# A change to a kernel

A Trainium2 kernel in Tile. Each change is traced through the code before it is run; then its result is given, and at the end why.

## The inputs

From the reference program:

~~~python
D_MODEL = 1024
BATCH = 1
SEQ = 2048
DEPTH = 1
CHUNK = 64
N_META = 16
N_MIXERS = 4
NORM_EPS = 1e-6
S5_GROUP = 16
S5_GROUPS = D_MODEL // S5_GROUP
S5_STATE = 64
S5_DT_MIN = 1e-3
S5_DT_MAX = 1e-1
RG_WIDTH = (4 * D_MODEL // 3) // 64 * 64
RG_BLOCKS = 16
RG_BLOCK = RG_WIDTH // RG_BLOCKS
RG_CONV = 4
RG_C = 8.0
SB_HEADS = 16
SB_HEAD_DIM = D_MODEL // SB_HEADS
SB_QBLOCK = 128
HG_HEADS = 8
HG_HEAD_DIM = D_MODEL // HG_HEADS
HG_BLOCK = math.gcd(CHUNK, N_META)
D_FF = (8 * D_MODEL // 3 + 127) // 128 * 128
FFN_CONV = 3
kernel_name = 'hybrid_streaming_encoder'
_first_inputs = setup_inputs
_narrow_inputs = setup_inputs
~~~

The reference program's inputs, by name, type and shape:

~~~text
x: float32 [1, 2048, 1024]
meta_tokens: float32 [16, 1024]
norm_mix: float32 [1, 1024]
norm_ffn: float32 [1, 1024]
s5_w_in: float32 [1, 1024, 1024]
s5_lam_re: float32 [1, 64, 64]
s5_lam_im: float32 [1, 64, 64]
s5_log_dt: float32 [1, 64]
s5_b_re: float32 [1, 64, 64, 16]
s5_b_im: float32 [1, 64, 64, 16]
s5_c_re: float32 [1, 64, 16, 64]
s5_c_im: float32 [1, 64, 16, 64]
s5_d: float32 [1, 1024]
s5_w_glu: float32 [1, 1024, 2048]
rg_w_in: float32 [0, 1024, 2688]
rg_conv_w: float32 [0, 4, 1344]
rg_conv_b: float32 [0, 1344]
rg_w_a: float32 [0, 16, 84, 84]
rg_b_a: float32 [0, 1344]
rg_w_i: float32 [0, 16, 84, 84]
rg_b_i: float32 [0, 1344]
rg_lambda: float32 [0, 1344]
rg_w_out: float32 [0, 1344, 1024]
sb_w_qkv: float32 [0, 1024, 3072]
sb_q_norm: float32 [0, 64]
sb_k_norm: float32 [0, 64]
sb_w_out: float32 [0, 1024, 1024]
hg_w_in: float32 [0, 1024, 4096]
hg_gamma: float32 [1, 1024]
hg_o_norm: float32 [0, 1024]
hg_w_out: float32 [0, 1024, 1024]
ffn_w_up: float32 [1, 1024, 5632]
ffn_conv_w: float32 [1, 3, 5632]
ffn_conv_b: float32 [1, 5632]
ffn_w_down: float32 [1, 2816, 1024]
~~~

## The kernel

This version passes the check below.

~~~python
import math
from contextlib import ExitStack
import concourse.bass as bass
import concourse.tile as tile
from concourse import mybir
from concourse.masks import make_identity
from concourse._compat import with_exitstack
F16 = mybir.dt.float16
F32 = mybir.dt.float32
AF = mybir.ActivationFunctionType
ALU = mybir.AluOpType
P = 128
D = 1024
DK = 8
T = 16
NCB = 8
G = 8
FF = 2816
NF = 22
EPS = 1e-6
WS = 16.0
YS = 0.25
GS = 64.0
AS = 1.0 / 16.0
def _split(v, bits):
    m, e = math.frexp(v)
    return math.ldexp(math.floor(m * 2.0 ** bits), e - bits)
TWO_PI = 2.0 * math.pi
CW1 = _split(TWO_PI, 10)
CW2 = _split(TWO_PI - CW1, 10)
CW3 = TWO_PI - CW1 - CW2
RND = 1.5 * 2.0 ** 23
PI_IN = 3.1415925
@with_exitstack
def tile_kernel(ctx: ExitStack, tc: tile.TileContext, x, meta, norm_mix, norm_ffn, w_in, lam_re, lam_im, log_dt,
                b_re, b_im, c_re, c_im, d_skip, w_glu, w_up, conv_w, conv_b, w_down, out):
    nc = tc.nc
    V, A, PE, PO, SY = nc.vector, nc.scalar, nc.tensor, nc.gpsimd, nc.sync
    x3 = x[0].rearrange("(k t) d -> t k d", t=T)
    o3 = out[0].rearrange("(k t) d -> t k d", t=T)
    const = ctx.enter_context(tc.tile_pool(name="const", bufs=1))
    dram = ctx.enter_context(tc.tile_pool(name="dram", bufs=1, space=bass.MemoryType.DRAM))
    ident = const.tile([P, P], F32, name="ident")
    make_identity(nc, ident)
    mhalf = const.tile([P, 1], F32, name="mhalf")
    V.memset(mhalf, -0.5)
    gains = const.tile([P, 16], F32, name="gains")
    cwt = const.tile([P, 4, 44], F32, name="cwt")
    yd = dram.tile([T, P, D], F32, name="yd")
    ymd = dram.tile([P, 2, NCB], F32, name="ymd")
    h1d = dram.tile([T, P, D], F32, name="h1d")
    wud = dram.tile([44, P, DK, 2, P], F16, name="wud")
    wdd = dram.tile([NF, P, 2, D], F16, name="wdd")
    def rstd_of(pool, ss, n, nm):
        ms = pool.tile([P, 1], F32, tag="ms", name=f"ms{nm}")
        PO.tensor_scalar(ms[:n], ss[:n], 1.0 / D, EPS, op0=ALU.mult, op1=ALU.add)
        r = pool.tile([P, 1], F32, tag="rs", name=f"rs{nm}")
        PO.tensor_tensor(r[:n], ms[:n], mhalf[:n], op=ALU.pow)
        return r
    def mm3(ps, sh, sl, mh, ml, first, last):
        PE.matmul(out=ps, lhsT=sh, rhs=mh, start=first, stop=False)
        PE.matmul(out=ps, lhsT=sh, rhs=ml, start=False, stop=False)
        PE.matmul(out=ps, lhsT=sl, rhs=mh, start=False, stop=last)
    with ExitStack() as c2:
        big = c2.enter_context(tc.tile_pool(name="big", bufs=1))
        ld = c2.enter_context(tc.tile_pool(name="ld", bufs=2))
        s5 = c2.enter_context(tc.tile_pool(name="s5", bufs=1))
        ps_u = c2.enter_context(tc.tile_pool(name="ps_u", bufs=2, space=bass.MemoryType.PSUM))
        ps_v = c2.enter_context(tc.tile_pool(name="ps_v", bufs=1, space=bass.MemoryType.PSUM))
        ps_t = c2.enter_context(tc.tile_pool(name="ps_t", bufs=2, space=bass.MemoryType.PSUM))
        ps_y = c2.enter_context(tc.tile_pool(name="ps_y", bufs=2, space=bass.MemoryType.PSUM))
        hnT = [big.tile([P, DK, T, P], F16, name=f"hnT{i}") for i in range(2)]
        hmT = [big.tile([P, DK, T], F16, name=f"hmT{i}") for i in range(2)]
        def load_x(r):
            n = P if r < T else T
            xt = ld.tile([P, D], F32, tag="xt", bufs=3, name=f"xt{r}")
            SY.dma_start(out=xt[:n], in_=x3[T - 1 - r] if r < T else meta)
            return xt
        def norm_a(r, xt):
            n = P if r < T else T
            lo = ld.tile([P, D], F16, tag="lo", name=f"lo{r}")
            ss = ld.tile([P, 1], F32, tag="ss", name=f"ss{r}")
            A.activation(lo[:n], xt[:n], AF.Square, accum_out=ss[:n])
            return lo, rstd_of(ld, ss, n, f"a{r}")
        def norm_b(r, xt, lo, rs):
            n = P if r < T else T
            hi = ld.tile([P, D], F16, tag="hi", name=f"hi{r}")
            A.activation(hi[:n], xt[:n], AF.Copy, scale=rs[:n])
            V.scalar_tensor_tensor(lo[:n], xt[:n], rs[:n], hi[:n], op0=ALU.mult, op1=ALU.subtract)
            for t, s in zip(hnT if r < T else hmT, (hi, lo)):
                SY.dma_start_transpose(out=t[:, :, r, :] if r < T else t, in_=s[:n])
        NG = NCB * G
        pre = s5.tile([P, NG, T + 1], F32, name="pre")
        pim = s5.tile([P, NG, T + 1], F32, name="pim")
        coef = s5.tile([P, 4, NG], F32, name="coef")
        asc = s5.tile([P, 7, 2, 32], F32, name="asc")
        sgn = const.tile([P, 1], F32, name="sgn")
        eye = const.tile([P, T], F32, name="eye")
        ddg = s5.tile([P, 16, T], F32, name="ddg")
        def setup():
            gst = ld.tile([16, P], F32, tag="gst", bufs=1, name="gst")
            SY.dma_start(out=gst[0:8], in_=norm_mix[0].rearrange("(a p) -> a p", p=P))
            SY.dma_start(out=gst[8:16], in_=norm_ffn[0].rearrange("(a p) -> a p", p=P))
            tg = ps_t.tile([P, 512], F32, tag="t", name="tg")
            PE.transpose(out=tg[:, 0:16], in_=gst, identity=ident[:16, :16])
            V.tensor_scalar(gains, tg[:, 0:16], WS, None, op0=ALU.mult)
            zero = ld.tile([P, 7 * T], F32, tag="zero", bufs=1, name="zero")
            V.memset(zero, 0.0)
            for i in range(2):
                A.dma_start(out=kd[i].rearrange("h g x -> (h g) x")[:, 0:7 * T], in_=zero)
        def params():
            V.memset(sgn[0:64], 1.0)
            V.memset(sgn[64:128], -1.0)
            lst = ld.tile([64, 2, 2, 64], F32, tag="lst", bufs=1, name="lst")
            for i, l in enumerate((lam_re, lam_im)):
                for c in range(2):
                    A.dma_start(out=lst[:, i, c], in_=l[0])
            ldt = ld.tile([64, 1], F32, tag="ldt", bufs=1, name="ldt")
            A.dma_start(out=ldt, in_=log_dt.rearrange("a g -> g a"))
            dcol = ld.tile([P, 16], F32, tag="dcol", bufs=1, name="dcol")
            V.memset(dcol, 0.0)
            for i in range(4):
                A.dma_start(out=dcol[32 * i:32 * i + 16],
                            in_=d_skip[0].rearrange("(cb i h) -> i h cb", i=4, h=16)[i])
            def tmp(nm):
                t = ld.tile([P, NG], F32, tag=f"q_{nm}", bufs=1, name=f"q_{nm}")
                return t
            ee, mag, n, s, hs, co, abm = (tmp(v) for v in ("ee", "mag", "n", "s", "hs", "co", "abm"))
            V.memset(ee, math.e)
            dt = ld.tile([64, 1], F32, tag="dt", bufs=1, name="dt")
            yield
            PO.tensor_tensor(dt, ee[:64, 0:1], ldt, op=ALU.pow)
            yield
            zst = ld.tile([64, 2, 2, 64], F32, tag="zst", bufs=1, name="zst")
            V.tensor_scalar(zst, lst, dt, None, op0=ALU.mult)
            yield
            lam = ld.tile([P, 4, NG], F32, tag="lam", bufs=1, name="lam")
            tl = ps_t.tile([P, 4, NG], F32, tag="t", name="tl")
            for j, src in enumerate((lst, zst)):
                for i in range(2):
                    PE.transpose(out=tl[:, 2 * j + i], in_=src[:, i].rearrange("g c p -> g (c p)"),
                                 identity=ident[:64, :64])
            V.tensor_copy(lam, tl)
            lr, li, z, an = (lam[:, i] for i in range(4))
            yield
            for i in range(8):
                PO.tensor_tensor(mag[:, 8 * i:8 * i + 8], ee[:, 8 * i:8 * i + 8], z[:, 8 * i:8 * i + 8], op=ALU.pow)
                if i % 2:
                    yield
            for i in range(4):
                V.tensor_copy(eye[32 * i:32 * i + 32], ident[32 * i:32 * i + 32, 32 * i:32 * i + 16])
            V.tensor_scalar(n, an, 1.0 / TWO_PI, RND, op0=ALU.mult, op1=ALU.add)
            V.tensor_tensor(ddg, dcol.unsqueeze(2).to_broadcast([P, 16, T]),
                            eye.unsqueeze(1).to_broadcast([P, 16, T]), op=ALU.mult)
            V.tensor_scalar(n, n, -RND, None, op0=ALU.add)
            for cst in (CW1, CW2, CW3):
                V.scalar_tensor_tensor(an, n, -cst, an, op0=ALU.mult, op1=ALU.add)
            V.tensor_scalar(an, an, PI_IN, -PI_IN, op0=ALU.min, op1=ALU.max)
            yield
            A.activation(s, an, AF.Sin)
            A.activation(hs, an, AF.Sin, scale=0.5)
            den, t1, t2, cr, ci = (tmp(v) for v in ("den", "t1", "t2", "cr", "ci"))
            V.memset(pre[:, :, 0], 1.0)
            V.memset(pim[:, :, 0], 0.0)
            V.tensor_tensor(t1, lr, lr, op=ALU.mult)
            V.tensor_tensor(t2, li, li, op=ALU.mult)
            V.tensor_tensor(den, t1, t2, op=ALU.add)
            V.reciprocal(den, den)
            yield
            ar, ai = pre[:, :, 1], pim[:, :, 1]
            V.tensor_tensor(co, hs, hs, op=ALU.mult)
            V.tensor_scalar(co, co, -2.0, 1.0, op0=ALU.mult, op1=ALU.add)
            V.tensor_tensor(ai, mag, s, op=ALU.mult)
            V.tensor_tensor(ar, mag, co, op=ALU.mult)
            V.tensor_scalar(abm, ar, -1.0, None, op0=ALU.add)
            yield
            V.tensor_tensor(t1, abm, lr, op=ALU.mult)
            V.tensor_tensor(t2, ai, li, op=ALU.mult)
            V.tensor_tensor(s, ai, lr, op=ALU.mult)
            V.tensor_tensor(co, abm, li, op=ALU.mult)
            V.tensor_tensor(t1, t1, t2, op=ALU.add)
            V.tensor_tensor(s, s, co, op=ALU.subtract)
            V.tensor_tensor(cr, t1, den, op=ALU.mult)
            V.tensor_tensor(ci, s, den, op=ALU.mult)
            V.tensor_copy(coef[:, 0], cr)
            V.tensor_scalar(coef[:, 1], ci, sgn, -1.0, op0=ALU.mult, op1=ALU.mult)
            V.tensor_scalar(coef[:, 2], cr, sgn, -1.0, op0=ALU.mult, op1=ALU.mult)
            V.tensor_copy(coef[:, 3], ci)
            yield
            m = 1
            while m < T:
                a_ = slice(1, m + 1)
                b_ = slice(m + 1, 2 * m + 1)
                sh = [P, NG, m]
                cr_, ci_ = (t[:, :, m:m + 1].to_broadcast(sh) for t in (pre, pim))
                w = [s5.tile([P, 2, NG, 8], F32, tag="wit", bufs=2, name=f"pw{m}_{i}") for i in range(2)]
                w = [w[i // 2][:, i % 2] for i in range(4)]
                V.tensor_tensor(w[0][:, :, :m], pre[:, :, a_], cr_, op=ALU.mult)
                V.tensor_tensor(w[1][:, :, :m], pim[:, :, a_], ci_, op=ALU.mult)
                V.tensor_tensor(w[2][:, :, :m], pre[:, :, a_], ci_, op=ALU.mult)
                V.tensor_tensor(w[3][:, :, :m], pim[:, :, a_], cr_, op=ALU.mult)
                V.tensor_tensor(pre[:, :, b_], w[0][:, :, :m], w[1][:, :, :m], op=ALU.subtract)
                V.tensor_tensor(pim[:, :, b_], w[2][:, :, :m], w[3][:, :, :m], op=ALU.add)
                m *= 2
                yield
            ta = ps_t.tile([P, 512], F32, tag="t", name="ta")
            for i, t in enumerate((pre, pim)):
                for e in range(2):
                    PE.matmul(out=ta[64 * e:64 * e + 64, 32 * i:32 * i + 32], lhsT=ident[:, 0:64],
                              rhs=t.rearrange("p (q e) t -> p e q t", e=2)[:, e, :, T], start=True, stop=True)
            V.tensor_copy(asc[:, 0].rearrange("p a b -> p (a b)"), ta[:, 0:64])
            yield
            for l in range(6):
                r0, i0 = asc[:, l, 0], asc[:, l, 1]
                t3 = ld.tile([P, 32], F32, tag="t3", bufs=1, name=f"t3_{l}")
                t4 = ld.tile([P, 32], F32, tag="t4", bufs=1, name=f"t4_{l}")
                V.tensor_tensor(t3, r0, r0, op=ALU.mult)
                V.tensor_tensor(t4, i0, i0, op=ALU.mult)
                V.scalar_tensor_tensor(asc[:, l + 1, 1], r0, 2.0, i0, op0=ALU.mult, op1=ALU.mult)
                V.tensor_tensor(asc[:, l + 1, 0], t3, t4, op=ALU.subtract)
                if l % 2:
                    yield
        kd = [dram.tile([T, G, 23 * T], F32, name=f"kd{i}") for i in range(2)]
        ud = [dram.tile([T, P, P + 1], F32, name=f"ud{i}") for i in range(3)]
        wv = w_in[0].rearrange("(dk p) n -> p dk n", p=P)
        wt, U = {}, {}
        def load_win(cb):
            st = ld.tile([P, DK, P], F32, tag="wst", bufs=1, name=f"wst{cb}")
            SY.dma_start(out=st, in_=wv[:, :, cb * P:(cb + 1) * P])
            return st
        def split_win(cb, st):
            ws = []
            for i in range(2):
                t = ld.tile([P, DK, 16, 8], F16, tag=f"win{i}", bufs=3, name=f"win{i}_{cb}")
                ws.append(t)
            for dk in range(DK):
                src = st[:, dk].rearrange("p (g h) -> p h g", h=16)
                A.activation(ws[0][:, dk], src, AF.Copy, scale=gains[:, dk:dk + 1])
                V.scalar_tensor_tensor(ws[1][:, dk], src, gains[:, dk:dk + 1], ws[0][:, dk], op0=ALU.mult,
                                       op1=ALU.subtract)
            wt[cb] = [t.rearrange("p dk h g -> p dk (h g)") for t in ws]
        um = {}
        def emit_u_meta(cb):
            wh, wl = wt[cb]
            ps = ps_u.tile([P, T], F32, tag="u", name=f"um{cb}")
            for dk in range(DK):
                mm3(ps, wh[:, dk], wl[:, dk], hmT[0][:, dk], hmT[1][:, dk], dk == 0, dk == DK - 1)
            t = s5.tile([P, T], F32, tag="um", bufs=3, name=f"ums{cb}")
            A.activation(t, ps, AF.Copy, scale=1.0 / WS)
            um[cb] = t
        done = set()
        def emit_u(cb, q):
            wh, wl = wt[cb]
            ps = ps_u.tile([P, 4, P], F32, tag="u", name=f"u{cb}_{q}")
            for dk in range(DK):
                mm3(ps, wh[:, dk], wl[:, dk], hnT[0][:, dk, 4 * q:4 * q + 4], hnT[1][:, dk, 4 * q:4 * q + 4],
                    dk == 0, dk == DK - 1)
            us = s5.tile([P, 4, P + 1], F32, tag="us", bufs=2, name=f"us{cb}_{q}")
            A.activation(us[:, :, 1:P + 1], ps, AF.Copy, scale=1.0 / WS)
            for i in range(4):
                r = 4 * q + i
                V.tensor_copy(us[:, i, 0:1], um[cb][:, T - 1 - r:T - r])
            SY.dma_start(out=ud[cb % 3][4 * q:4 * q + 4].rearrange("r c k -> c r k"), in_=us)
            done.add((cb, q))
        def load_u(cb):
            U[cb] = s5.tile([P, 2, G, P + 1], F32, tag="U", bufs=2, name=f"U{cb}")
            for f in range(2):
                SY.dma_start(out=U[cb][:, f], in_=ud[cb % 3][8 * f:8 * f + 8].rearrange(
                    "r (h g) k -> (r h) g k", g=G))
        Win, CA, Toep, Bb, Z, S, WI, CS, KS = {}, {}, {}, {}, {}, {}, {}, {}, {}
        def load_bc(cb):
            gs = slice(G * cb, G * cb + G)
            xs = []
            for i in range(2):
                t = s5.tile([P, G, T], F32, tag=f"X{i}", name=f"X{i}_{cb}")
                for c, b in enumerate((b_re, b_im) if i == 0 else (b_im, b_re)):
                    SY.dma_start(out=t[64 * c:64 * c + 64], in_=b[0, gs].rearrange("g p h -> p g h"))
                xs.append(t)
            ct = s5.tile([P, 3, 64], F32, tag="ct", name=f"ct{cb}")
            for i, cc in enumerate((c_re, c_im, c_re)):
                SY.dma_start(out=ct[:, i], in_=cc[0, gs].rearrange("g h p -> (g h) p"))
            return xs, ct
        def gen_b(cb, xs):
            gs = slice(G * cb, G * cb + G)
            cf = [coef[:, i, gs].unsqueeze(2).to_broadcast([P, G, T]) for i in range(4)]
            bb = s5.tile([P, G + 1, T], F32, tag="bb", name=f"bb{cb}")
            bs = s5.tile([P, G, T], F32, tag="bs", name=f"bs{cb}")
            t1 = s5.tile([P, G, T], F32, tag="bt1", name=f"bt1_{cb}")
            t2 = s5.tile([P, G, T], F32, tag="bt2", name=f"bt2_{cb}")
            V.memset(bb[:, G], 0.0)
            V.tensor_tensor(t1, xs[0], cf[0], op=ALU.mult)
            V.tensor_tensor(t2, xs[1], cf[1], op=ALU.mult)
            yield
            V.tensor_tensor(bb[:, 0:G], t1, t2, op=ALU.add)
            yield
            V.tensor_tensor(t1, xs[1], cf[2], op=ALU.mult)
            V.tensor_tensor(t2, xs[0], cf[3], op=ALU.mult)
            yield
            V.tensor_tensor(bs, t1, t2, op=ALU.subtract)
            yield
            Bb[cb] = bb
            WI[cb] = []
            sh = [P, G, 8, T]
            for f in range(2):
                wit = s5.tile([P, G, 8, T], F32, tag="wit", bufs=2, name=f"wit{cb}_{f}")
                tm = s5.tile([P, G, 8, T], F32, tag="tmp", name=f"wtm{cb}_{f}")
                ts_ = slice(8 * f, 8 * f + 8)
                V.tensor_tensor(wit, pre[:, gs, ts_].unsqueeze(3).to_broadcast(sh),
                                bb[:, 0:G].unsqueeze(2).to_broadcast(sh), op=ALU.mult)
                yield
                V.tensor_tensor(tm, pim[:, gs, ts_].unsqueeze(3).to_broadcast(sh),
                                bs.unsqueeze(2).to_broadcast(sh), op=ALU.mult)
                yield
                V.tensor_tensor(wit, wit, tm, op=ALU.add)
                WI[cb].append(wit)
                yield
        def transp(cb, ct):
            win = s5.tile([P, 2, G, P], F32, tag="Win", name=f"Win{cb}")
            for f in range(2):
                for gq in range(2):
                    pt = ps_t.tile([P, 4, P], F32, tag="t", name=f"wt{cb}_{f}_{gq}")
                    for i in range(4):
                        PE.transpose(out=pt[:, i], in_=WI[cb][f][:, 4 * gq + i].rearrange("p a b -> p (a b)"),
                                     identity=ident)
                    A.copy(win[:, f, 4 * gq:4 * gq + 4], pt)
            Win[cb] = win
            pc = ps_t.tile([P, 2, P], F32, tag="t", name=f"pc{cb}")
            for i in range(2):
                PE.transpose(out=pc[:, i], in_=ct[:, i:i + 2].rearrange("p a b -> p (a b)"), identity=ident)
            cs = s5.tile([P, 2, G, T], F32, tag="cs", name=f"cs{cb}")
            A.activation(cs[:, 0].rearrange("p a b -> p (a b)"), pc[:, 0], AF.Copy, scale=sgn)
            A.activation(cs[:, 1].rearrange("p a b -> p (a b)"), pc[:, 1], AF.Copy, scale=-1.0)
            CS[cb] = cs
        def gen_c(cb):
            cs = CS[cb]
            ca = s5.tile([P, G, T + 1, T], F32, tag="CA", name=f"CA{cb}")
            sh = [P, 4, T + 1, T]
            for gh in range(2):
                g4 = slice(4 * gh, 4 * gh + 4)
                gg = slice(G * cb + 4 * gh, G * cb + 4 * gh + 4)
                tm = s5.tile([P, 4, T + 1, T], F32, tag="tmp", name=f"ctm{cb}_{gh}")
                V.tensor_tensor(ca[:, g4], pre[:, gg].unsqueeze(3).to_broadcast(sh),
                                cs[:, 0, g4].unsqueeze(2).to_broadcast(sh), op=ALU.mult)
                V.tensor_tensor(tm, pim[:, gg].unsqueeze(3).to_broadcast(sh),
                                cs[:, 1, g4].unsqueeze(2).to_broadcast(sh), op=ALU.mult)
                V.tensor_tensor(ca[:, g4], ca[:, g4], tm, op=ALU.add)
            CA[cb] = ca
        def emit_k(cb):
            ca = CA[cb]
            kp = ps_t.tile([P, 2, 256], F32, tag="t", name=f"kp{cb}")
            bf = Bb[cb].rearrange("p g h -> p (g h)")
            for b in range(2):
                for i in range(4):
                    g = 4 * b + i
                    PE.matmul(out=kp[32 * i:32 * i + 32, b], lhsT=bf[:, 16 * g:16 * g + 32],
                              rhs=ca[:, g, 0:T].rearrange("p a b -> p (a b)"), start=True, stop=True)
            ks = s5.tile([P, 2, 256], F32, tag="ks", name=f"ks{cb}")
            A.copy(ks[:, :, T:256], kp[:, :, T:256])
            V.tensor_tensor(ks[:, :, 0:T], kp[:, :, 0:T], ddg[:, 2 * cb:2 * cb + 2], op=ALU.add)
            k_ = kd[cb % 2]
            for i in range(4):
                SY.dma_start(out=k_.rearrange("h (b i) x -> i h b x", i=4)[i, :, :, 7 * T:],
                             in_=ks[32 * i:32 * i + 16])
            tp = s5.tile([P, G, 256], F32, tag="Toep", name=f"Toep{cb}")
            for r in range(8):
                SY.dma_start(out=tp[16 * r:16 * r + 16], in_=k_[:, :, 16 * r:16 * r + 256])
            Toep[cb] = tp
        def emit_v(cb):
            vp = ps_v.tile([P, 4, 2, P], F32, tag="v", name=f"vp{cb}")
            s = s5.tile([P, 4, 2, P], F32, tag="S", name=f"S{cb}")
            for q in range(4):
                for c in range(2):
                    for f in range(2):
                        for e in range(2):
                            g = 2 * q + e
                            PE.matmul(out=vp[64 * e:64 * e + 64, q, c], lhsT=Win[cb][:, f, g, 64 * c:64 * c + 64],
                                      rhs=U[cb][:, f, g, 0:P], start=(f == 0), stop=(f == 1))
                if q % 2:
                    A.copy(s[:, q - 1:q + 1].rearrange("p a b c -> p (a b c)"),
                           vp[:, q - 1:q + 1].rearrange("p a b c -> p (a b c)"))
            S[cb] = s
        def cstep(cb, l, dst, src, n, nm):
            s = S[cb]
            sh = [P, 4, 2, n]
            fr, fi = (asc[:, l, i, 4 * cb:4 * cb + 4].unsqueeze(2).unsqueeze(3).to_broadcast(sh) for i in range(2))
            ta = s5.tile([P, 4, 2, 64], F32, tag="sta", name=f"sta{nm}")
            tb = s5.tile([P, 4, 2, 64], F32, tag="stb", name=f"stb{nm}")
            V.tensor_tensor(ta[:, :, :, :n], s[:, :, :, src], fr, op=ALU.mult)
            V.tensor_tensor(tb[:, :, :, :n], s[:, :, :, src], fi, op=ALU.mult)
            yield
            V.tensor_tensor(s[:, :, :, dst], s[:, :, :, dst], ta[:, :, :, :n], op=ALU.add)
            yield
            V.tensor_tensor(s[:, :, 0, dst], s[:, :, 0, dst], tb[:, :, 1, :n], op=ALU.subtract)
            V.tensor_tensor(s[:, :, 1, dst], s[:, :, 1, dst], tb[:, :, 0, :n], op=ALU.add)
            yield
        def scan(cb):
            for l in range(3):
                st = 1 << l
                n = P // (2 * st)
                yield from cstep(cb, l, slice(2 * st - 1, P, 2 * st), slice(st - 1, P - st, 2 * st), n, f"{cb}u{l}")
            for k in range(4):
                dd = 1 << k
                n = 16 - dd
                yield from cstep(cb, 3 + k, slice(8 * dd + 7, P, 8), slice(7, P - 8 * dd, 8), n, f"{cb}k{k}")
            for l in (2, 1, 0):
                st = 1 << l
                n = P // (2 * st) - 1
                yield from cstep(cb, l, slice(3 * st - 1, P, 2 * st), slice(2 * st - 1, P - st, 2 * st), n,
                                 f"{cb}d{l}")
        def emit_z(cb):
            z = s5.tile([P, G, P], F32, tag="Z", name=f"Z{cb}")
            for c in range(2):
                for e in range(2):
                    SY.dma_start(out=z.rearrange("p (q e) k -> p e q k", e=2)[64 * c:64 * c + 64, e],
                                 in_=S[cb][64 * e:64 * e + 64, :, c])
            Z[cb] = z
        def emit_y(cb):
            u, tp, ca, z = U[cb], Toep[cb], CA[cb], Z[cb]
            mp = ps_y.tile([P, 2], F32, tag="y", name=f"mp{cb}")
            for b in range(2):
                for f in range(2):
                    c0 = 224 if f == 0 else 96
                    for i in range(4):
                        g = 4 * b + i
                        PE.matmul(out=mp[32 * i:32 * i + 32, b:b + 1], lhsT=tp[:, g, c0:c0 + 32],
                                  rhs=u[:, 1 - f, g, 0:1], start=(f == 0), stop=(f == 1))
            mf = s5.tile([P, 2], F32, tag="mf", name=f"mf{cb}")
            A.activation(mf, mp, AF.Gelu_apprx_tanh)
            SY.dma_start(out=ymd[:, :, cb], in_=mf)
            yf = s5.tile([P, T, G, T], F32, tag="yf", name=f"yf{cb}")
            for gp in range(4):
                yp = ps_y.tile([P, 2, 256], F32, tag="y", name=f"yp{cb}_{gp}")
                for i in range(2):
                    g = 2 * gp + i
                    PE.matmul(out=yp[:, i], lhsT=u[:, 1, g, 1:P + 1], rhs=tp[:, g], start=True, stop=False)
                    PE.matmul(out=yp[:, i, P:256], lhsT=u[:, 0, g, 1:P + 1], rhs=tp[:, g, 0:P], start=False, stop=False)
                    PE.matmul(out=yp[:, i], lhsT=z[:, g], rhs=ca[:, g, 1:T + 1].rearrange("p a b -> p (a b)"),
                              start=False, stop=True)
                A.activation(yf[:, :, 2 * gp:2 * gp + 2].rearrange("p t g h -> p g t h"),
                             yp.rearrange("p g (t h) -> p g t h", h=T), AF.Gelu_apprx_tanh)
            SY.dma_start(out=yd[0:T, :, cb * P:(cb + 1) * P].rearrange("t k c -> k t c"),
                         in_=yf.rearrange("p t g h -> p t (g h)"))
        def drive(*gens):
            gens = list(gens)
            while gens:
                for g in list(gens):
                    if next(g, 0) == 0:
                        gens.remove(g)
        with tc.manual_schedule():
            par = params()
            next(par)
            seq = [T] + list(range(T))
            xt, na = {}, {}
            for r in seq[:3]:
                xt[r] = load_x(r)
                if r == 0:
                    ws = {0: load_win(0)}
            setup()
            next(par)
            na[T] = norm_a(T, xt[T])
            for i, r in enumerate(seq):
                if i + 1 < len(seq):
                    r1 = seq[i + 1]
                    na[r1] = norm_a(r1, xt[r1])
                norm_b(r, xt.pop(r), *na.pop(r))
                if i + 3 < len(seq):
                    xt[seq[i + 3]] = load_x(seq[i + 3])
                if r == 0:
                    split_win(0, ws.pop(0))
                    ws[1] = load_win(1)
                    bc = load_bc(0)
                    emit_u_meta(0)
                if r == 2:
                    split_win(1, ws.pop(1))
                    ws[2] = load_win(2)
                    emit_u_meta(1)
                if r == 5:
                    split_win(2, ws.pop(2))
                    emit_u_meta(2)
                next(par, 0)
                if r % 2:
                    next(par, 0)
                if r == 13:
                    drive(par)
                    drive(gen_b(0, bc[0]))
                if r == 14:
                    transp(0, bc[1])
                for cq in {3: ((0, 0), (1, 0)), 7: ((2, 0), (0, 1), (1, 1)), 11: ((2, 1), (0, 2), (1, 2)),
                           15: ((0, 3), (1, 3))}.get(r, ()):
                    emit_u(*cq)
            ws3 = load_win(3)
            split_win(3, ws3)
            emit_u_meta(3)
            load_u(0)
            quads = [(cb, q) for cb in range(2, NCB) for q in range(4) if (cb, q) not in done]
            takes = [3, 3, 3, 3, 3, 4, 3, 0]
            wn = 4
            for p in range(NCB):
                take = quads[:takes[p]]
                quads = quads[takes[p]:]
                if p + 1 < NCB:
                    bcn = load_bc(p + 1)
                    if all((p + 1, q) in done for q in range(4)):
                        load_u(p + 1)
                if wn < NCB:
                    wsn = load_win(wn)
                emit_v(p)
                gen_c(p)
                if take:
                    emit_u(*take[0])
                emit_k(p)
                sc = scan(p)
                gb = gen_b(p + 1, bcn[0]) if p + 1 < NCB else iter(())
                drive(sc, gb)
                for cq in take[1:]:
                    emit_u(*cq)
                    if p + 1 < NCB and p + 1 not in U and all((p + 1, q) in done for q in range(4)):
                        load_u(p + 1)
                if wn < NCB:
                    split_win(wn, wsn)
                    emit_u_meta(wn)
                    wn += 1
                emit_z(p)
                if p + 1 < NCB:
                    transp(p + 1, bcn[1])
                    if p + 1 not in U:
                        load_u(p + 1)
                emit_y(p)
        cst = ld.tile([44, 4, P], F32, tag="cst", bufs=1, name="cst")
        for i in range(3):
            A.dma_start(out=cst[:, i], in_=conv_w[0, i].rearrange("(a p) -> a p", p=P))
        A.dma_start(out=cst[:, 3], in_=conv_b[0].rearrange("(a p) -> a p", p=P))
        tcv = ps_t.tile([P, 4, 44], F32, tag="t", name="tcv")
        for i in range(4):
            PE.transpose(out=tcv[:, i], in_=cst[:, i], identity=ident[:44, :44])
        V.tensor_scalar(cwt[:, 0:3], tcv[:, 0:3], 1.0 / WS, None, op0=ALU.mult)
        V.tensor_copy(cwt[:, 3], tcv[:, 3])
    act_ctx = ctx.enter_context(tc.tile_pool(name="hn2", bufs=1))
    h2T = [act_ctx.tile([P, DK, T, P], F16, name=f"h2T{i}") for i in range(2)]
    m2T = [act_ctx.tile([P, DK, T], F16, name=f"m2T{i}") for i in range(2)]
    with ExitStack() as c3:
        gw = c3.enter_context(tc.tile_pool(name="gw", bufs=1))
        gp = c3.enter_context(tc.tile_pool(name="gp", bufs=2))
        ps = c3.enter_context(tc.tile_pool(name="psg", bufs=8, space=bass.MemoryType.PSUM))
        wg = [gw.tile([P, DK, 2 * D], F16, name=f"wg{i}") for i in range(2)]
        for dk in range(DK):
            for hh in range(2):
                cs_ = slice(D * hh, D * hh + D)
                st = gp.tile([P, D], F32, tag="wst", bufs=2, name=f"gst{dk}_{hh}")
                SY.dma_start(out=st, in_=w_glu[0, dk * P:(dk + 1) * P, cs_])
                A.activation(wg[0][:, dk, cs_], st, AF.Copy, scale=GS)
                V.scalar_tensor_tensor(wg[1][:, dk, cs_], st, GS, wg[0][:, dk, cs_], op0=ALU.mult, op1=ALU.subtract)
        def glu(t):
            n = P if t < T else 2
            nt = P if t < T else 16
            yT = [gp.tile([P, DK, P], F16, tag=f"yT{i}", name=f"yT{i}_{t}") for i in range(2)]
            if t < T:
                yt = gp.tile([P, D], F32, tag="yt", bufs=1, name=f"yt{t}")
                SY.dma_start(out=yt[:n], in_=yd[t, 0:n])
                yh = [gp.tile([P, D], F16, tag=f"yh{i}", bufs=1, name=f"yh{i}_{t}") for i in range(2)]
                A.activation(yh[0][:n], yt[:n], AF.Copy, scale=YS)
                V.scalar_tensor_tensor(yh[1][:n], yt[:n], YS, yh[0][:n], op0=ALU.mult, op1=ALU.subtract)
                for i in range(2):
                    SY.dma_start_transpose(out=yT[i][:, :, 0:nt], in_=yh[i][0:nt])
            else:
                yt = gp.tile([P, 2, DK], F32, tag="yt", bufs=1, name=f"yt{t}")
                for b in range(2):
                    for tt in range(2):
                        SY.dma_start(out=yt[64 * b:64 * b + 64, tt],
                                     in_=ymd.rearrange("(i t h) b cb -> b t i h cb", t=2, h=16)[b, tt])
                ytr = yt.rearrange("p t c -> p c t")
                A.activation(yT[0][:, :, 0:2], ytr, AF.Copy, scale=YS)
                V.scalar_tensor_tensor(yT[1][:, :, 0:2], ytr, YS, yT[0][:, :, 0:2], op0=ALU.mult, op1=ALU.subtract)
            xt = gp.tile([P, D], F32, tag="x2", bufs=1, name=f"x2_{t}")
            SY.dma_start(out=xt[:n], in_=x3[t] if t < T else meta[14:16])
            pt = [ps.tile([P, 512], F32, tag="g", name=f"g{t}_{i}") for i in range(4)]
            for dk in range(DK):
                for (s, m) in ((0, 0), (0, 1), (1, 0)):
                    for o in range(4):
                        PE.matmul(out=pt[o][:n], lhsT=yT[s][:, dk, 0:n], rhs=wg[m][:, dk, 512 * o:512 * o + 512],
                                  start=(dk == 0 and s + m == 0), stop=(dk == DK - 1 and s == 1))
            sg = gp.tile([P, D], F32, tag="sg", bufs=1, name=f"sg{t}")
            h1 = gp.tile([P, D], F32, tag="h1", name=f"h1_{t}")
            for o in range(2):
                cs_ = slice(512 * o, 512 * o + 512)
                A.activation(sg[:n, cs_], pt[2 + o][:n], AF.Sigmoid, scale=1.0 / (GS * YS))
                V.scalar_tensor_tensor(sg[:n, cs_], pt[o][:n], 1.0 / (GS * YS), sg[:n, cs_], op0=ALU.mult, op1=ALU.mult)
                V.tensor_tensor(h1[:n, cs_], sg[:n, cs_], xt[:n, cs_], op=ALU.add)
            if t < T:
                SY.dma_start(out=h1d[t], in_=h1)
            ss = gp.tile([P, 1], F32, tag="ss", name=f"ss2_{t}")
            hi = gp.tile([P, D], F16, tag="hi", name=f"hi2_{t}")
            lo = gp.tile([P, D], F16, tag="lo", name=f"lo2_{t}")
            if t == T:
                V.memset(hi[0:16], 0.0)
                V.memset(lo[0:16], 0.0)
            A.activation(sg[:n], h1[:n], AF.Square, accum_out=ss[:n])
            rs = rstd_of(gp, ss, n, f"b{t}")
            A.activation(hi[:n], h1[:n], AF.Copy, scale=rs[:n])
            V.scalar_tensor_tensor(lo[:n], h1[:n], rs[:n], hi[:n], op0=ALU.mult, op1=ALU.subtract)
            for d_, s_ in zip(h2T if t < T else m2T, (hi, lo)):
                SY.dma_start_transpose(out=d_[:, :, t, :] if t < T else d_, in_=s_[:nt])
        def split_up(i):
            dk, qt = divmod(i, 4)
            w = 2 * FF // 4
            st = gp.tile([P, w], F32, tag="wus", name=f"wus{i}")
            A.dma_start(out=st, in_=w_up[0, dk * P:(dk + 1) * P, w * qt:w * qt + w])
            g = gains[:, 8 + dk:9 + dk]
            hi = gp.tile([P, w], F16, tag="wuh", name=f"wuh{i}")
            lo = gp.tile([P, w], F16, tag="wul", name=f"wul{i}")
            A.activation(hi, st, AF.Copy, scale=g)
            V.scalar_tensor_tensor(lo, st, g, hi, op0=ALU.mult, op1=ALU.subtract)
            for j, t in enumerate((hi, lo)):
                A.dma_start(out=wud[11 * qt:11 * qt + 11, :, dk, j].rearrange("c p n -> p c n"),
                            in_=t.rearrange("p (c n) -> p c n", n=P))
        def split_down(f):
            st = gp.tile([P, D], F32, tag="wus", name=f"wds{f}")
            A.dma_start(out=st, in_=w_down[0, f * P:(f + 1) * P])
            t = gp.tile([P, 2, D], F16, tag="wdh", bufs=1, name=f"wdh{f}")
            A.activation(t[:, 0], st, AF.Copy, scale=GS)
            V.scalar_tensor_tensor(t[:, 1], st, GS, t[:, 0], op0=ALU.mult, op1=ALU.subtract)
            A.dma_start(out=wdd[f], in_=t)
        glu(T)
        work = [(split_up, i) for i in range(32)] + [(split_down, i) for i in range(NF)]
        for t in range(T):
            glu(t)
            for fn, i in work[4 * t:4 * t + 4]:
                fn(i)
    fa = ctx.enter_context(tc.tile_pool(name="fa", bufs=1))
    fp = ctx.enter_context(tc.tile_pool(name="fp", bufs=2))
    ps = ctx.enter_context(tc.tile_pool(name="psf", bufs=8, space=bass.MemoryType.PSUM))
    act = [fa.tile([P, NF, T, 64], F16, name=f"act{i}") for i in range(2)]
    halo = fa.tile([P, 44, 2], F32, name="halo")
    for kb in range(2):
        for f in range(NF):
            ys = []
            for ab in range(2):
                c = f + NF * ab
                w = fp.tile([P, DK, 2, P], F16, tag=f"wu{ab}", name=f"wu{kb}_{c}")
                SY.dma_start(out=w, in_=wud[c])
                hu = fp.tile([P, 18, 64], F32, tag=f"hu{ab}", bufs=1, name=f"hu{kb}_{c}")
                if kb == 0:
                    pm = ps.tile([P, 2], F32, tag="f", name=f"pm{c}")
                    for dk in range(DK):
                        mm3(pm, w[:, dk, 0], w[:, dk, 1], m2T[0][:, dk, 0:2], m2T[1][:, dk, 0:2], dk == 0, dk == DK - 1)
                    A.copy(hu[:, 0:2, 0], pm)
                else:
                    V.tensor_copy(hu[:, 0:2, 0], halo[:, c])
                pu = []
                for hf in range(2):
                    pp = ps.tile([P, 8, 64], F32, tag="f", name=f"pu{kb}_{c}_{hf}")
                    js, ks_ = slice(8 * hf, 8 * hf + 8), slice(64 * kb, 64 * kb + 64)
                    for dk in range(DK):
                        mm3(pp, w[:, dk, 0], w[:, dk, 1], h2T[0][:, dk, js, ks_], h2T[1][:, dk, js, ks_], dk == 0,
                            dk == DK - 1)
                    A.copy(hu[:, 2 + 8 * hf:10 + 8 * hf], pp)
                    pu.append(pp)
                A.copy(hu[:, 0:2, 1:64], hu[:, 16:18, 0:63])
                if kb == 0:
                    V.tensor_copy(halo[:, c], hu[:, 16:18, 63])
                y = fp.tile([P, T, 64], F32, tag=f"y{ab}", bufs=1, name=f"y{kb}_{c}")
                for hf in range(2):
                    o = slice(8 * hf, 8 * hf + 8)
                    A.activation(y[:, o], pu[hf], AF.Identity, bias=cwt[:, 3, c:c + 1], scale=cwt[:, 2, c:c + 1])
                V.scalar_tensor_tensor(y, hu[:, 1:17], cwt[:, 1, c:c + 1], y, op0=ALU.mult, op1=ALU.add)
                V.scalar_tensor_tensor(y, hu[:, 0:16], cwt[:, 0, c:c + 1], y, op0=ALU.mult, op1=ALU.add)
                ys.append(y)
            A.activation(ys[0], ys[0], AF.Silu)
            V.scalar_tensor_tensor(ys[1], ys[0], AS, ys[1], op0=ALU.mult, op1=ALU.mult)
            A.copy(act[0][:, f], ys[1])
            V.tensor_tensor(act[1][:, f], ys[1], act[0][:, f], op=ALU.subtract)
        for r in range(2):
            po = [ps.tile([P, 512], F32, tag="f", name=f"po{kb}_{r}_{i}") for i in range(8)]
            for f in range(NF):
                w = fp.tile([P, 2, D], F16, tag="wd", bufs=3, name=f"wd{kb}_{r}_{f}")
                SY.dma_start(out=w, in_=wdd[f])
                for t4 in range(4):
                    js = slice(8 * r + 2 * t4, 8 * r + 2 * t4 + 2)
                    a0, a1 = (act[i][:, f, js].rearrange("p a b -> p (a b)") for i in range(2))
                    for n2 in range(2):
                        cs_ = slice(512 * n2, 512 * n2 + 512)
                        mm3(po[2 * t4 + n2], a0, a1, w[:, 0, cs_], w[:, 1, cs_], f == 0, f == NF - 1)
            for t4 in range(4):
                j0 = 8 * r + 2 * t4
                hr = fp.tile([P, D], F32, tag="hr", name=f"hr{kb}_{r}_{t4}")
                for jj in range(2):
                    SY.dma_start(out=hr[64 * jj:64 * jj + 64], in_=h1d[j0 + jj, 64 * kb:64 * kb + 64])
                for n2 in range(2):
                    cs_ = slice(512 * n2, 512 * n2 + 512)
                    V.scalar_tensor_tensor(hr[:, cs_], po[2 * t4 + n2], 1.0 / (GS * AS), hr[:, cs_], op0=ALU.mult,
                                           op1=ALU.add)
                for jj in range(2):
                    SY.dma_start(out=o3[j0 + jj, 64 * kb:64 * kb + 64], in_=hr[64 * jj:64 * jj + 64])
_INS = ['x', 'meta_tokens', 'norm_mix', 'norm_ffn', 's5_w_in', 's5_lam_re', 's5_lam_im', 's5_log_dt', 's5_b_re',
        's5_b_im', 's5_c_re', 's5_c_im', 's5_d', 's5_w_glu', 'ffn_w_up', 'ffn_conv_w', 'ffn_conv_b', 'ffn_w_down']
_OUTS = [((1, 2048, 1024), 'float32')]
def kernel(**inputs):
    import numpy as _np
    import concourse.bacc as _bacc
    import concourse.tile as _tile
    from concourse import mybir as _mybir
    from concourse.bass_utils import run_bass_kernel_spmd as _run
    nc = _bacc.Bacc("TRN2", target_bir_lowering=False, num_devices=1)
    arrays, args = {}, []
    for name in _INS:
        a = _np.ascontiguousarray(inputs[name])
        arrays[f"in_{name}_dram"] = a
        args.append(nc.dram_tensor(f"in_{name}_dram", a.shape, _mybir.dt.from_np(a.dtype), kind="ExternalInput").ap())
    for i, (shape, dtype) in enumerate(_OUTS):
        dt = _mybir.dt.from_np(_np.dtype(dtype))
        args.append(nc.dram_tensor(f"out_{i}_dram", shape, dt, kind="ExternalOutput").ap())
    with _tile.TileContext(nc) as tc:
        tile_kernel(tc, *args)
    r = _run(nc, [arrays], core_ids=[0])
    got = tuple(r.results[0][f"out_{i}_dram"] for i in range(len(_OUTS)))
    return got[0]
~~~

## The check

Each version is built for the chip and then run in the instruction-level simulator with its race detector on. The run must end, and the outputs must be finite and agree with the reference within bounds. A version can fail by a data race, a semaphore race, a deadlock, NaN or inf, wrong values, a read of memory that it has not written, or a refusal by the build. The simulator fills memory that was never written with NaN and refuses most reads of bytes that still belong to an earlier tile. Tile gives a tile its slot at its first write; tiles of one tag take their slots in the order in which the code first writes them, while other ready work may be reordered; a deadlock over slots is found when the kernel is built.

## Change 1, to the kernel above

~~~diff
--- before.py
+++ after.py
@@ -71,24 +71,27 @@
         ps_y = c2.enter_context(tc.tile_pool(name="ps_y", bufs=2, space=bass.MemoryType.PSUM))
         hnT = [big.tile([P, DK, T, P], F16, name=f"hnT{i}") for i in range(2)]
         hmT = [big.tile([P, DK, T], F16, name=f"hmT{i}") for i in range(2)]
+        xtags = ("S", "Z", "CA", "CA")
+        hl = s5.tile([P, 2, 2, D], F16, tag="yf", name="hl")
+        junk = s5.tile([P, D], F32, tag="Toep", name="junk")
         def load_x(r):
             n = P if r < T else T
-            xt = ld.tile([P, D], F32, tag="xt", bufs=3, name=f"xt{r}")
+            tag = xtags[(r + 1) % 17 % 4]
+            xt = s5.tile([P, D], F32, tag=tag, bufs=2 if tag == "CA" else 1, name=f"xt{r}")
             SY.dma_start(out=xt[:n], in_=x3[T - 1 - r] if r < T else meta)
             return xt
         def norm_a(r, xt):
             n = P if r < T else T
-            lo = ld.tile([P, D], F16, tag="lo", name=f"lo{r}")
             ss = ld.tile([P, 1], F32, tag="ss", name=f"ss{r}")
-            A.activation(lo[:n], xt[:n], AF.Square, accum_out=ss[:n])
-            return lo, rstd_of(ld, ss, n, f"a{r}")
-        def norm_b(r, xt, lo, rs):
+            A.activation(junk[:n], xt[:n], AF.Square, accum_out=ss[:n])
+            return rstd_of(ld, ss, n, f"a{r}")
+        def norm_b(r, xt, rs):
             n = P if r < T else T
-            hi = ld.tile([P, D], F16, tag="hi", name=f"hi{r}")
-            A.activation(hi[:n], xt[:n], AF.Copy, scale=rs[:n])
-            V.scalar_tensor_tensor(lo[:n], xt[:n], rs[:n], hi[:n], op0=ALU.mult, op1=ALU.subtract)
+            hi, lo = hl[:n, r % 2, 0], hl[:n, r % 2, 1]
+            A.activation(hi, xt[:n], AF.Copy, scale=rs[:n])
+            V.scalar_tensor_tensor(lo, xt[:n], rs[:n], hi, op0=ALU.mult, op1=ALU.subtract)
             for t, s in zip(hnT if r < T else hmT, (hi, lo)):
-                SY.dma_start_transpose(out=t[:, :, r, :] if r < T else t, in_=s[:n])
+                SY.dma_start_transpose(out=t[:, :, r, :] if r < T else t, in_=s)
         NG = NCB * G
         pre = s5.tile([P, NG, T + 1], F32, name="pre")
         pim = s5.tile([P, NG, T + 1], F32, name="pim")
@@ -107,7 +110,7 @@
             zero = ld.tile([P, 7 * T], F32, tag="zero", bufs=1, name="zero")
             V.memset(zero, 0.0)
             for i in range(2):
-                A.dma_start(out=kd[i].rearrange("h g x -> (h g) x")[:, 0:7 * T], in_=zero)
+                SY.dma_start(out=kd[i].rearrange("h g x -> (h g) x")[:, 0:7 * T], in_=zero)
         def params():
             V.memset(sgn[0:64], 1.0)
             V.memset(sgn[64:128], -1.0)
@@ -117,11 +120,6 @@
                     A.dma_start(out=lst[:, i, c], in_=l[0])
             ldt = ld.tile([64, 1], F32, tag="ldt", bufs=1, name="ldt")
             A.dma_start(out=ldt, in_=log_dt.rearrange("a g -> g a"))
-            dcol = ld.tile([P, 16], F32, tag="dcol", bufs=1, name="dcol")
-            V.memset(dcol, 0.0)
-            for i in range(4):
-                A.dma_start(out=dcol[32 * i:32 * i + 16],
-                            in_=d_skip[0].rearrange("(cb i h) -> i h cb", i=4, h=16)[i])
             def tmp(nm):
                 t = ld.tile([P, NG], F32, tag=f"q_{nm}", bufs=1, name=f"q_{nm}")
                 return t
@@ -142,6 +140,11 @@
                                  identity=ident[:64, :64])
             V.tensor_copy(lam, tl)
             lr, li, z, an = (lam[:, i] for i in range(4))
+            dcol = ld.tile([P, 16], F32, tag="dcol", bufs=1, name="dcol")
+            V.memset(dcol, 0.0)
+            for i in range(4):
+                SY.dma_start(out=dcol[32 * i:32 * i + 16],
+                             in_=d_skip[0].rearrange("(cb i h) -> i h cb", i=4, h=16)[i])
             yield
             for i in range(8):
                 PO.tensor_tensor(mag[:, 8 * i:8 * i + 8], ee[:, 8 * i:8 * i + 8], z[:, 8 * i:8 * i + 8], op=ALU.pow)
@@ -246,20 +249,21 @@
             for dk in range(DK):
                 mm3(ps, wh[:, dk], wl[:, dk], hmT[0][:, dk], hmT[1][:, dk], dk == 0, dk == DK - 1)
             t = s5.tile([P, T], F32, tag="um", bufs=3, name=f"ums{cb}")
-            A.activation(t, ps, AF.Copy, scale=1.0 / WS)
+            A.activation(t, ps[:, ::-1], AF.Copy, scale=1.0 / WS)
             um[cb] = t
         done = set()
+        ups = {}
         def emit_u(cb, q):
             wh, wl = wt[cb]
             ps = ps_u.tile([P, 4, P], F32, tag="u", name=f"u{cb}_{q}")
             for dk in range(DK):
                 mm3(ps, wh[:, dk], wl[:, dk], hnT[0][:, dk, 4 * q:4 * q + 4], hnT[1][:, dk, 4 * q:4 * q + 4],
                     dk == 0, dk == DK - 1)
+            ups[cb, q] = ps
+        def evict_u(cb, q):
             us = s5.tile([P, 4, P + 1], F32, tag="us", bufs=2, name=f"us{cb}_{q}")
-            A.activation(us[:, :, 1:P + 1], ps, AF.Copy, scale=1.0 / WS)
-            for i in range(4):
-                r = 4 * q + i
-                V.tensor_copy(us[:, i, 0:1], um[cb][:, T - 1 - r:T - r])
+            PO.tensor_copy(us[:, :, 0:1], um[cb][:, 4 * q:4 * q + 4].unsqueeze(2))
+            A.activation(us[:, :, 1:P + 1], ups.pop((cb, q)), AF.Copy, scale=1.0 / WS)
             SY.dma_start(out=ud[cb % 3][4 * q:4 * q + 4].rearrange("r c k -> c r k"), in_=us)
             done.add((cb, q))
         def load_u(cb):
@@ -333,7 +337,7 @@
             CS[cb] = cs
         def gen_c(cb):
             cs = CS[cb]
-            ca = s5.tile([P, G, T + 1, T], F32, tag="CA", name=f"CA{cb}")
+            ca = s5.tile([P, G, T + 1, T], F32, tag="CA", bufs=2, name=f"CA{cb}")
             sh = [P, 4, T + 1, T]
             for gh in range(2):
                 g4 = slice(4 * gh, 4 * gh + 4)
@@ -414,7 +418,7 @@
                     SY.dma_start(out=z.rearrange("p (q e) k -> p e q k", e=2)[64 * c:64 * c + 64, e],
                                  in_=S[cb][64 * e:64 * e + 64, :, c])
             Z[cb] = z
-        def emit_y(cb):
+        def emit_y(cb, mid=None):
             u, tp, ca, z = U[cb], Toep[cb], CA[cb], Z[cb]
             mp = ps_y.tile([P, 2], F32, tag="y", name=f"mp{cb}")
             for b in range(2):
@@ -429,6 +433,8 @@
             SY.dma_start(out=ymd[:, :, cb], in_=mf)
             yf = s5.tile([P, T, G, T], F32, tag="yf", name=f"yf{cb}")
             for gp in range(4):
+                if gp == 2 and mid:
+                    mid()
                 yp = ps_y.tile([P, 2, 256], F32, tag="y", name=f"yp{cb}_{gp}")
                 for i in range(2):
                     g = 2 * gp + i
@@ -448,27 +454,30 @@
                         gens.remove(g)
         with tc.manual_schedule():
             par = params()
-            next(par)
             seq = [T] + list(range(T))
             xt, na = {}, {}
-            for r in seq[:3]:
+            for r in seq[:2]:
                 xt[r] = load_x(r)
-                if r == 0:
-                    ws = {0: load_win(0)}
+            ws = {0: load_win(0)}
+            next(par)
+            for r in seq[2:4]:
+                xt[r] = load_x(r)
+            next(par)
             setup()
-            next(par)
             na[T] = norm_a(T, xt[T])
+            plan = {3: ["m00"], 4: ["m10"], 5: ["e00"], 6: ["e10", "m20"], 7: ["m01"], 8: ["e20", "m11"],
+                    9: ["e01"], 10: ["e11", "m21"], 11: ["m02"], 12: ["e21", "m12"], 13: ["e02"], 14: ["e12"],
+                    15: ["m03", "m13", "e03", "e13"]}
             for i, r in enumerate(seq):
                 if i + 1 < len(seq):
                     r1 = seq[i + 1]
                     na[r1] = norm_a(r1, xt[r1])
-                norm_b(r, xt.pop(r), *na.pop(r))
-                if i + 3 < len(seq):
-                    xt[seq[i + 3]] = load_x(seq[i + 3])
+                norm_b(r, xt.pop(r), na.pop(r))
+                if i + 4 < len(seq):
+                    xt[seq[i + 4]] = load_x(seq[i + 4])
                 if r == 0:
                     split_win(0, ws.pop(0))
                     ws[1] = load_win(1)
-                    bc = load_bc(0)
                     emit_u_meta(0)
                 if r == 2:
                     split_win(1, ws.pop(1))
@@ -477,6 +486,7 @@
                 if r == 5:
                     split_win(2, ws.pop(2))
                     emit_u_meta(2)
+                    bc = load_bc(0)
                 next(par, 0)
                 if r % 2:
                     next(par, 0)
@@ -485,19 +495,23 @@
                     drive(gen_b(0, bc[0]))
                 if r == 14:
                     transp(0, bc[1])
-                for cq in {3: ((0, 0), (1, 0)), 7: ((2, 0), (0, 1), (1, 1)), 11: ((2, 1), (0, 2), (1, 2)),
-                           15: ((0, 3), (1, 3))}.get(r, ()):
-                    emit_u(*cq)
-            ws3 = load_win(3)
-            split_win(3, ws3)
+                for e in plan.get(r, ()):
+                    (emit_u if e[0] == "m" else evict_u)(int(e[1]), int(e[2]))
+            gen_c(0)
+            load_u(0)
+            ws[3] = load_win(3)
+            split_win(3, ws.pop(3))
             emit_u_meta(3)
-            load_u(0)
             quads = [(cb, q) for cb in range(2, NCB) for q in range(4) if (cb, q) not in done]
             takes = [3, 3, 3, 3, 3, 4, 3, 0]
             wn = 4
             for p in range(NCB):
                 take = quads[:takes[p]]
                 quads = quads[takes[p]:]
+                def after(cq):
+                    evict_u(*cq)
+                    if p + 1 < NCB and p + 1 not in U and all((p + 1, q) in done for q in range(4)):
+                        load_u(p + 1)
                 if p + 1 < NCB:
                     bcn = load_bc(p + 1)
                     if all((p + 1, q) in done for q in range(4)):
@@ -505,27 +519,22 @@
                 if wn < NCB:
                     wsn = load_win(wn)
                 emit_v(p)
-                gen_c(p)
-                if take:
-                    emit_u(*take[0])
                 emit_k(p)
-                sc = scan(p)
-                gb = gen_b(p + 1, bcn[0]) if p + 1 < NCB else iter(())
-                drive(sc, gb)
-                for cq in take[1:]:
+                for cq in take:
                     emit_u(*cq)
-                    if p + 1 < NCB and p + 1 not in U and all((p + 1, q) in done for q in range(4)):
-                        load_u(p + 1)
+                    after(cq)
+                drive(scan(p))
+                emit_z(p)
+                if p + 1 < NCB:
+                    drive(gen_b(p + 1, bcn[0]))
+                    emit_y(p, lambda: transp(p + 1, bcn[1]))
+                    gen_c(p + 1)
+                else:
+                    emit_y(p)
                 if wn < NCB:
                     split_win(wn, wsn)
                     emit_u_meta(wn)
                     wn += 1
-                emit_z(p)
-                if p + 1 < NCB:
-                    transp(p + 1, bcn[1])
-                    if p + 1 not in U:
-                        load_u(p + 1)
-                emit_y(p)
         cst = ld.tile([44, 4, P], F32, tag="cst", bufs=1, name="cst")
         for i in range(3):
             A.dma_start(out=cst[:, i], in_=conv_w[0, i].rearrange("(a p) -> a p", p=P))
~~~

### Trace

1. Hunks, in the diff's order.
 - `load_x`, `norm_a` and `norm_b`: x tiles move from `ld` tag `xt` to `s5` tags S, Z and CA (CA with 2 slots). Scratch `junk` takes tag Toep and `hl` takes tag yf. The `hi` and `lo` tiles go.
 - `setup`: the zero fill of `kd` moves from the A queue to SY.
 - `params`: `dcol` and its loads move after `lam`.
 - `emit_u_meta`: reads `ps[:, ::-1]`. `emit_u` is split: the matmuls stay and leave `ups[cb, q]`; `evict_u` does the copy-out, with a Pool copy of the meta column.
 - `gen_c`: CA has `bufs=2`. `emit_y`: calls `mid` at gp 2.
 - Main loop: four x loads up front, a `plan` of m/e entries, and `bc` at r 5.
 - After the loop: `gen_c(0)` comes early. The per-block order changes: takes before the scan, `gen_b` and `transp` later, and `split_win` after `emit_y`.

2. Do the x tiles cycle without a clash? The index is `(r + 1) % 17 % 4`. r=16 gives S, 0 gives Z, 1 and 2 give CA, 3 gives S, and 15 gives S. The load of `seq[i + 4]` follows `norm_b` of `seq[i]`, which has the same tag. For i=0, r=3 takes S after `norm_b(16)`. For i=2, r=5 takes CA after r=1. For i=12, r=15 takes S after r=11. `S0` is written in `emit_v(0)`, `Z0` in `emit_z(0)` and `CA0` in `gen_c(0)`, all after the last `norm_b`. The order holds.

3. Sizes. S, Z and x are 4096 bytes each. `hl` is 2·2·1024·2 = 8192, as is `yf` (16·8·16·4). `junk` is 4096 under Toep's 8192. The second CA slot adds 8704, while `xt`, `hi` and `lo` drop 12288 + 8192. Space shrinks.

4. Does `hl` lose data? T=16 and r=0 both pick half 0, because 16 % 2 = 0. The second write is a write after the transposes' read, on bytes Tile tracks, so it waits. `junk` is only written, by A. `hl` is last read at r=15, and `yf0` comes in `emit_y(0)`. These uses only serialise.

5. `dcol` is memset and loaded before the yield after `lam`; `ddg` reads it in a later segment. `gains` is written by `setup` before `split_win(0)`. Both `next(par)` calls now precede `setup`, and they contain only memsets, loads and the Pool `pow`, none of which needs `gains`. Nothing is read early.

6. Reversed meta: `t[:, j] = ps[:, 15 - j]`. The copy uses `um[:, 4q:4q+4]`, so column r holds the old `um[:, 15 - r]`. Values agree. The Pool copy touches only SBUF (`us`, `um`), so the Trainium skill's ban on GpSimd touching PSUM is respected. Whether a slice of step -1 builds is not shown; the Trainium skill does allow step -1 as unit step on VectorE and says nothing for this ScalarE read.

7. Now the split `emit_u`. Does `ps_u`, with `bufs=2` and the single tag `u`, still have a free slot at each first write? A tile's slot is now held from the m entry until its e entry. Users of the tag in code order:
 - r=0: `um0` takes slot 0; it is read at once by `A.activation(t, ps[:, ::-1], ...)` and so is freed.
 - r=2: `um1` takes slot 1 and is freed in the same way.
 - r=3: "m00" takes slot 0, held in `ups`.
 - r=4: "m10" takes slot 1, held in `ups`.
 - r=5: the body reaches `split_win(2, ws.pop(2))`, `emit_u_meta(2)`, `bc = load_bc(0)` first. Only the end of the body runs `for e in plan.get(r, ())`, with "e00".
 So `um2` is to be written while both slots belong to `u0_0` and `u1_0`, whose only readers, the activations in `evict_u`, come later in the code.

8. Could "e00" run ahead on its engine? The copy-out in `evict_u` is an `A.activation`, and so is the read of `um2` inside `emit_u_meta(2)`. In code order A meets `um2`'s read first. That read needs PE's matmuls for `um2`; those need a slot; a slot needs `evict_u(0, 0)`, which stands behind that read on A. The Trainium skill states that ScalarE's queue is strict FIFO. The loop is closed: PE waits for A's later instruction, and A's earlier instruction waits for PE.

9. Would the scheduler move "e00" forward? All this stands inside `with tc.manual_schedule():`, whose name says that the written order is kept; its body is not printed. Under free reordering, "e00" needs only `m00`, `um0` and a `us` slot, all ready, so it could be hoisted and the cycle would dissolve. The surrounding code places each load after the release it needs, which fits kept order.

10. Does the rest of the plan fit two slots? From r=6: "e10" then "m20"; r=7 "m01"; r=8 "e20", "m11"; r=9 "e01"; r=10 "e11", "m21"; r=11 "m02"; r=12 "e21", "m12"; r=13 "e02"; r=14 "e12"; r=15 "m03", "m13", "e03", "e13". At most two are live, each with an evict before the next m. The plan counts the m entries but leaves out `um2`. `um3`, after the loop, finds both free.

11. The block loop. `quads` starts with (2,2) and has 22 entries; takes sum to 22. `win` and `um` have three slots. `split_win(5)` ends p=1 and reuses `win2`, whose last use (2,3) fell in p=0. `split_win(7)` ends p=3, after (4,3) in p=3. `load_u(4)` fires from `after((4, 3))` at p=3, so U[p+1] always exists before `emit_v(p+1)`.

12. Other reorderings. `gen_b(p+1)` rewrites `bb` after `emit_k(p)` read it. `transp(p+1)` rewrites `Win` and `cs` after `emit_v(p)` and `gen_c(p)`. `gen_c(p+1)` takes the second CA slot. `mid` uses `ps_t`, not `ps_y`, so `emit_y`'s banks are not caught in a cycle. The lambda is called within the same p.

13. Weighing. The values, spaces and later slots hold. The slot cycle at r=5 is met on every run if the written order is kept, and it is found while the kernel is built. The remaining doubts are whether `manual_schedule` keeps order and whether the -1 slice builds. The forecast is a deadlock over the `u` slots: `um2` waiting for `u0_0`, whose eviction is behind `um2`'s own read.

Verdict before the run: it deadlocks (chance of passing: 13 in 100).

### Result

The version deadlocked.

~~~text
DeadlockException: Deadlock detected!
Tile um2_453 (needed by I-454, InstMatmult from kernel.py::61) is waiting for a slot of tag 'u' of pool 'ps_u' (bufs=2); all of that tag's slots are held by u0_0_348, u1_0_398.
If the tiles on a line above must be live at the same time, raise bufs= for their tag or give some of them another tag.
  line 721, in kernel: with _tile.TileContext(nc) as tc:
~~~

## Trying a fix

Steps 7 and 8 found it: um2_453, needed by I-454, waits at r=5 for tag 'u' (bufs=2), held by u0_0_348 and u1_0_398. The repair must place "e00" before emit_u_meta(2), so it moves to the end of r=4, after "m10".

~~~diff
--- before.py
+++ after.py
@@ -466,5 +466,5 @@
             setup()
             na[T] = norm_a(T, xt[T])
-            plan = {3: ["m00"], 4: ["m10"], 5: ["e00"], 6: ["e10", "m20"], 7: ["m01"], 8: ["e20", "m11"],
+            plan = {3: ["m00"], 4: ["m10", "e00"], 6: ["e10", "m20"], 7: ["m01"], 8: ["e20", "m11"],
                     9: ["e01"], 10: ["e11", "m21"], 11: ["m02"], 12: ["e21", "m12"], 13: ["e02"], 14: ["e12"],
                     15: ["m03", "m13", "e03", "e13"]}
~~~

At r=5 only u1_0 is live, so um2 takes the slot that u0_0 gave up. Every later m entry still follows the evict it needs, with at most two live, and um0 exists before "e00". No space is added. What remains is a fault hidden so far, chiefly the reversed PSUM read ps[:, ::-1] or the SBUF total; both look likely to hold. Chance of passing: 83 in 100.

The patched version passed the check.

The pass confirms that moving "e00" one step up frees a slot for `um2`, though the patched version was not run on a chip. It cures the fault and keeps the split; the copy-out of `u0_0` now stands one loop step nearer its matmuls. "must place" is too strong: leaving "e00" at r=5 and moving "m10" there, before it, also keeps two slots enough.

## Why change 1 failed

Rule, from the page's slot rule and the message: a slot is freed only after its tile's last use, and with the written order kept that use must not stand, on its engine, behind the next request for the slot or an instruction that waits for that request. In the passing kernel `emit_u` read `ps` by `A.activation` immediately after its matmuls, so no `u` tile outlived the call.

On a chip. The build stops while the instructions are being ordered, so no program exists and nothing reaches a chip.

The trace in hindsight. The forecast was right, and by the true cause. Step 7 decided it, with the slot walk to `um2` at r=5.

Step 10 has one false phrase, "each with an evict before the next m": r=6 ends in "m20" and r=7 is "m01", with no evict between them. Two slots suffice there because "e00" and "e10" had emptied both, so the count of at most two live holds.

Step 9 rested on a guess from the name `manual_schedule`, whose body is not printed; the message fits kept order. The pass of the patched version settles that `ps[:, ::-1]` builds and that the outputs agree within bounds in the simulator. Recounts of the sizes, the x tags, the 22 takes and the `win` slots agree.

To carry over. When a change splits a produce-and-copy-out helper so that its PSUM tile stays live across other code, list every user of that tag in written order, helpers outside the new plan included, and check that a slot is free at each first write.
